# A change to a kernel

A Trainium2 kernel in raw Bass. Each change is traced through the code before it is run; then its result is given, and at the end why.

## The inputs

From the reference program:

~~~python
D_MODEL = 1024
BATCH = 1
SEQ = 256
DEPTH = 2
HEAD_DIM = 64
CONV_CH = 512
CONV_K = 3
FOX_HEADS = 8
FOX_WIDTH = FOX_HEADS * HEAD_DIM
EVEN_IN = 3 * CONV_CH + 3 * FOX_WIDTH + FOX_HEADS
Q_BLOCK = 128
NSA_GROUPS = 4
NSA_HPG = 4
NSA_HEADS = NSA_GROUPS * NSA_HPG
NSA_WIDTH = NSA_HEADS * HEAD_DIM
NSA_KV = NSA_GROUPS * HEAD_DIM
CMP_LEN = 32
CMP_STRIDE = 16
SLC_LEN = 64
SLC_TOPN = 16
WINDOW = 512
SLC_QCHUNK = 16
ODD_IN = NSA_WIDTH + 6 * NSA_KV + 3 * NSA_HEADS
REL_BUCKETS = 32
REL_MAX_DIST = 128
PEER_HEADS = 8
PEER_NKEYS = 128
PEER_EXPERTS = PEER_NKEYS * PEER_NKEYS
PEER_QDIM = 128
PEER_TOPK = 16
PEER_CHUNK = 128
N_EVEN = (DEPTH + 1) // 2
N_ODD = DEPTH // 2
EPS = 1e-6
NEG_INF = -1e30
FORCE_SCORE = 1e6
N_HEADS = D_MODEL // HEAD_DIM
SWA_Q_HEADS = N_HEADS // 2
SWA_KV_HEADS = max(1, SWA_Q_HEADS // 4)
MOBA_HEADS = N_HEADS - SWA_Q_HEADS
SWA_WIDTH = SWA_Q_HEADS * HEAD_DIM
SWA_KV_WIDTH = SWA_KV_HEADS * HEAD_DIM
MOBA_WIDTH = MOBA_HEADS * HEAD_DIM
def setup_inputs(seed=0):
    out = dict(first_inputs(seed))
    for name, value in second_inputs(seed + 1).items():
        if name != "x":
            out[name + "_2"] = value
    return out
def setup_inputs(seed=0):
    import zlib
    import numpy as np
    out = dict(_drawn_inputs(seed))
    spreads = {}
    factors = {'ada_b': 3.166,
     'even_q_g': 8.0,
     'even_k_g': 8.0,
     'odd_b_gate': 48.79,
     'odd_q_g': 8.0,
     'odd_k_g': 8.0,
     'odd_cmp_pos': 4.393,
     'ada_b_2': 2.764,
     'mix_b_in_2': 5.7,
     'attn_sinks_2': 4.736,
     'group_gain_2': 8.207,
     'rel_table': 4.234}
    for name, (base, spread) in spreads.items():
        noise = np.random.default_rng([zlib.crc32(name.encode()), seed]).standard_normal(out[name].shape)
        drawn = base * np.exp(spread * noise) if base else spread * noise
        out[name] = jnp.asarray(drawn.astype(out[name].dtype))
    for name, factor in factors.items():
        out[name] = (out[name] * factor).astype(out[name].dtype)
    return out
~~~

## The kernel

This version passes the check below. Parts that the changes do not touch are left out, as marked.

~~~python
import math
from contextlib import ExitStack
import numpy as np
import concourse.bass as bass
from concourse import mybir
F32 = mybir.dt.float32
F32R = mybir.dt.float32r
U32 = mybir.dt.uint32
ALU = mybir.AluOpType
ACT = mybir.ActivationFunctionType
AX = mybir.AxisListType
P = 128
S = 256
TT = S // P
D = 1024
KD = D // P
HD = 64
SCALE = HD ** -0.5
EPS = 1e-6
BIG = 1e30
FMAX = 3.0e38
UNIT = 1024
SLOTS = 4
FF = 2816
NF = FF // P
NE = 128
PH = 8
TOPK = 16
NCMP = 15
CMP_LEN = 32
GB = 4
# ... lines 32 to 39 stand in the diff
FIRST = 2 * KD
EARLY = 6 * KD
HYB_BANK = (1, 2, 4, 5, 6, 7, 1, 2)
ADA_FFN = EARLY + 96
NVEC = 30
TW = 384
_COLS = [("ident", P), ("ones", P), ("bd", P), ("iota", P), ("cmask", TW), ("rowmask", 1),
         ("adab", NVEC * KD), ("norm", 4 * KD), ("pre", 6 * KD), ("post", 6 * KD),
         ("convw", 12), ("bf", 1), ("fqg", 1), ("fkg", 1), ("nqg", 1), ("nkg", 3),
         ("pos", 2 * CMP_LEN), ("w2", 2 * P), ("keys", 2 * NE), ("bgate", 48),
         ("mixb", 2 * 13), ("gain", 2 * KD), ("sinks", 2 * 8)]
COL = {}
_at = 0
for _n, _w in _COLS:
    COL[_n] = (_at, _w)
    _at += _w
NPAR = _at
TAB = {"rel": (0, 16), "rel2": (16, 16), "hot": (32, 512), "mask": (544, 512), "mask2": (1056, 512)}
NTAB = 1568
MIX0_FILL = [(1,), (2,), (3, 4), (5,), (6, 7), (8,), (9, 10), (11,), ()]
MIX0_BANK = (0, 1, 6, 7)
MIX0_UNITS = 1 + 24 + 8
MIX1_UNITS = 15 + 6 + 8 + 8
MIX1_FILL = {0: (0,), 1: (1,), 2: (2,), 3: (3,), 4: (4,), 5: (5, 6), 6: (7,), 7: (8,), 8: (9,), 9: (10,), 10: (14, 11),
             11: (12, 15, 20), 12: (13, 21), 13: (22,), 14: (16, 23), 15: (24, 30), 16: (25,), 17: (26,), 18: (27,), 19: (31,)}
MIX1_COMPRESS = (4, 6, 8, 9, 10, 11, 12, 13)
MIX1_BLOCKS = [(1, 0), (1, 1), (2, 0), (2, 1), (0, 0), (0, 1), (1, 2), (2, 2), (0, 2), (1, 3), (2, 3), (0, 3)]
PIECE0 = 22
PEER_UNITS = 8 + 2 * NE
FFN_UNITS = 3 * NF
HYB_UNITS = 2 + 16 + 8
HYB_SPLIT = 12 + 8
PHASES = ["mix0", "peer0", "mix1", "peer1", "ffn0", "hyb0", "ffn1", "ffn2", "hyb1", "ffn3"]
_SIZE = {"mix0": MIX0_UNITS, "mix1": MIX1_UNITS, "peer": PEER_UNITS, "ffn": FFN_UNITS, "hyb": HYB_UNITS}
def phase_units(name):
    return _SIZE[name] if name in _SIZE else _SIZE[name[:-1]]
def program(nc, xT, par, tab, vrow, cond, ada, stream, outT, upto=None):
    phases = PHASES[:upto]
    start = {}
    units = 0
    for ph in phases:
        start[ph] = units
        units += phase_units(ph)
    att0 = {"mix0": 0, "mix1": 8, "hyb0": 8 + 48, "hyb1": 8 + 48 + 16}
    pair0 = {"mix0": 1, "mix1": 5, "hyb0": 13, "hyb1": 21}
    bias0 = {"hyb0": 0, "hyb1": 4}
    hn0 = {"mix0": 0, "mix1": 8}
    split0, nsplit = {}, 0
    for ph in PHASES:
# ... lines 89 to 101 left out
    with ExitStack() as ctx:
# ... lines 103 to 113 left out
        ps = [ctx.enter_context(nc.psum_tensor(f"ps{i}", [P, 512], F32)) for i in range(8)]
# ... lines 115 to 122 left out
        arena = sb("arena", [P, NE, S])
# ... lines 124 to 126 left out
        flat = arena[:].rearrange("p a b -> p (a b)")
# ... lines 128 to 199 left out
        hparts = over("hidden_parts", "arena", [P, 2, NF, S], sum_at)
# ... lines 201 to 218 left out
        gel = [ps[6 + k][:, 0:S] for k in range(2)]
# ... lines 220 to 227 left out
        og = over("gained_outputs", "arena", [P, 2, KD, S], og_at)
        ahi = over("expert_high", "pick", [P, 2, S])
# ... lines 230 to 282 left out
        o_read = sem("o_read")
        bias_in = [sem(f"bias_in{e}") for e in range(2)]
        kv_out = sem("kv_out")
        kv_raw = sem("kv_raw")
        blk_ready = sem("blk_ready")
        cmp_h = sem("cmp_h")
        cmp_mm = sem("cmp_mm")
        cmp_vc = sem("cmp_vc")
        y_part = sem("y_part")
        y_taken = sem("y_taken")
        gate_z = sem("gate_z")
        gate_s = sem("gate_s")
        gate_ready = sem("gate_ready")
        og_ready = sem("og_ready")
        og_low = sem("og_low")
        osq_ready = sem("osq_ready")
        og_sum = sem("og_sum")
        og_std = sem("og_std")
        y_mixed = sem("y_mixed")
        h_free = sem("h_free")
        y_bank = sem("y_bank")
        pq_ready = sem("pq_ready")
        ps_ready = sem("ps_ready")
        ps_read = sem("ps_read")
        gelu_ready = sem("gelu_ready")
        rexp_in = sem("rexp_in")
        rexp_out = sem("rexp_out")
        route_ready = sem("route_ready")
        routeT_ready = sem("routeT_ready")
        routeT_read = sem("routeT_read")
        column_ready = sem("column_ready")
        gates_split = sem("gates_split")
        ones_ready = sem("ones_ready")
        unit_mult = sem("unit_mult")
        x_saved = sem("x_saved")
        x_back = sem("x_back")
        hot_ready = sem("hot_ready")
        hot2_ready = sem("hot2_ready")
        g_ready = sem("g_ready")
        g_read = sem("g_read")
        out_done = sem("out_done")
        xhi_ready = sem("xhi_ready")
        xlo_ready = sem("xlo_ready")
        whi_ready = sem("whi_ready")
        wlo_ready = sem("wlo_ready")
        ahi_ready = sem("ahi_ready")
        alo_ready = sem("alo_ready")
        hhi_ready = sem("hhi_ready")
        hlo_ready = sem("hlo_ready")
# ... lines 332 to 337 stand in the diff
        def cmp_cols(tt):
            o = (1 - tt) * P + CMP_LEN - 1
            return slice(o, o + 16 * (NCMP - 1) + 1, 16)
        def full_cols(tt):
            return slice(0, P) if tt == 0 else slice(P, TW)
        mix1_insts = [dict(kind=kind, i=i, half=half, f=f, chunk=2 * i + half)
                      for kind, i in MIX1_BLOCKS for half in range(2) for f in range(2)]
        def slot_of(unit):
            return ring[:, unit % SLOTS, :].rearrange("p (k n) -> p k n", k=KD)
        def wait_unit(pe, unit, it=0, per=0):
            pe.wait_ge(loaded[unit % SLOTS], it * (per // SLOTS * 16) + 16 * (unit // SLOTS + 1))
        def parts_of(unit, n):
            return whi[:, n % 2, :], wlo[:, unit % SLOTS, :]
        def wait_used(eng, unit, it=0, per=0):
            eng.wait_ge(unit_done, it * per + unit + 1)
        def wait_alone(eng, semaphore, value):
            eng.wait_ge(semaphore, value)
            eng.sem_inc(passed, 1)
        block = ctx.enter_context(nc.Block())
        @block.sync
        def _(sp):
            sp.dma_start(cond_early, cond[0:1, 0:D].to_broadcast([P, D])).then_inc(c_in, 16)
            for k in range(FIRST // 2):
                sp.dma_start(ada_start[:, 2 * k:2 * k + 2, :],
                             ada[2 * k:2 * k + 2].rearrange("u p n -> p u n")).then_inc(ada_first[k], 16)
                if k == 1:
                    sp.dma_start(x[:], xT).then_inc(params_in, 16)
                if k == 3:
                    sp.dma_start(prm[:], par).then_inc(params_in, 16)
                    sp.dma_start(tabs[0:32, :], tab).then_inc(params_in, 16)
            for u in range(SLOTS):
                sp.dma_start(ring[:, u], stream[u]).then_inc(loaded[u], 16)
            rounds = units // SLOTS
            with sp.Fori(1, rounds) as i:
                for s in range(SLOTS):
                    sp.wait_ge(unit_done, i * SLOTS + (s - SLOTS + 1))
                    sp.dma_start(ring[:, s], stream[i * SLOTS + s]).then_inc(loaded[s], 16)
            for u in range(rounds * SLOTS, units):
                sp.wait_ge(unit_done, u - SLOTS + 1)
                sp.dma_start(ring[:, u % SLOTS], stream[u]).then_inc(loaded[u % SLOTS], 16)
            sp.wait_ge(x_ready, KD * len(phases))
            sp.dma_start(outT, x[:]).then_inc(out_done, 16)
            sp.wait_ge(out_done, 16)
        @block.tensor
        def _(pe):
            def products(out, unit, rhs, it=0, per=0, m=P, h_from=None, freed=None):
                w = slot_of(unit)
                wait_unit(pe, unit, it, per)
                for kt in range(KD):
# ... lines 387 to 512 left out
            def spread_t(unit, n, a, it, per, first, last):
                hi, lo = parts_of(unit, n)
                pe.wait_ge(whi_ready, it * per + (n + 1))
                pe.wait_ge(ahi_ready, it * per + (a + 1))
                for tt in range(TT):
                    toks = slice(tt * P, (tt + 1) * P)
                    for c, (act_part, w) in enumerate(((ahi, hi), (ahi, lo), (alo, hi))):
# ... lines 520 to 836 left out
            def peer(ph, l, u):
# ... lines 838 to 841 left out
                query(0)
                for hd in range(PH):
                    if hd + 1 < PH:
                        query(hd + 1)
                    pe.wait_ge(pq_ready, PH * l + hd + 1)
                    if hd >= 2:
                        pe.wait_ge(ps_read, PH * l + hd - 1)
                    for tt in range(TT):
                        for half in range(2):
                            rows_ = slice(half * HD, half * HD + HD)
                            mm = pe.matmul(ps[2 + 2 * (hd % 2) + half][:, tt * P:(tt + 1) * P],
                                           pq[rows_, hd % 2, tt * P:(tt + 1) * P], keys[rows_, :],
                                           start=True, stop=True)
                    mm.then_inc(ps_ready, 1)
                u += PH
                n = split0[ph] - NPLAIN
                for e in range(NPLAIN):
                    pe.wait_ge(gelu_ready, NE * l + e + 1)
                    products(ps[e % 2][:, 0:S], u + e, h, freed=h_free if e == NPLAIN - 1 else None)
                def expert(k, it=0, per=0):
                    pe.wait_ge(gelu_ready, it * per + (NE * l + k + 1))
                    products_split(ps[k % 2][:, 0:S], u + k, n + k, xhi, xlo, it, per)
                def expert_first(k):
                    out = ps[k % 2][:, 0:S]
                    hi, lo = (w.rearrange("p (k n) -> p k n", k=KD) for w in parts_of(u + k, n + k))
                    pe.wait_ge(gelu_ready, NE * l + k + 1)
                    pe.wait_ge(xhi_ready, xhi0[ph] + 4)
                    pe.wait_ge(wlo_ready, n + k + 1)
                    for kt in range(KD):
                        pe.matmul(out, hi[:, kt, :], xhi[:, kt, :], start=(kt == 0), stop=False)
                        pe.matmul(out, lo[:, kt, :], xhi[:, kt, :], start=False, stop=False)
                    for kt in range(KD):
                        if kt % 2 == 0:
                            pe.wait_ge(xlo_ready, xlo0[ph] + kt // 2 + 1)
                        mm = pe.matmul(out, hi[:, kt, :], xlo[:, kt, :], start=False, stop=(kt == KD - 1))
                    mm.then_inc(unit_done, 1)
                def gate(g, it=0, per=0):
                    pe.wait_ge(hot_ready, it * per + (S // 4 * l + g + 3))
                    pe.wait_ge(hot2_ready, it * per + (S // 4 * l + g + 1))
                    pe.wait_ge(g_read, it * per + (S // 4 * l + g + 3))
                    for t in range(4):
                        out = ps[4 + g % 2][:, t * NE:(t + 1) * NE]
                        pe.matmul(out, hot[:, g % 2, 2, t, :], hot[:, g % 2, 0, t, :], start=True, stop=False)
                        mm = pe.matmul(out, hot[:, g % 2, 2, t, :], hot[:, g % 2, 1, t, :], start=False, stop=True)
                    mm.then_inc(g_ready, 1)
                expert_first(NPLAIN)
                for k in range(NPLAIN + 1, NPLAIN + 4):
                    expert(k)
                with pe.Fori(0, (DIRECT - NPLAIN) // 4 - 1) as i:
# ... lines 891 to 897 stand in the diff
                                mm = pe.transpose(out[:, tt * P:(tt + 1) * P], r_out[:, tt, w, :], ident)
                        mm.then_inc(routeT_ready, 1)
                    expert(k)
                with pe.Fori(0, SINGLE // 4) as i:
                    for e in range(4):
                        expert(DIRECT + BEFORE + e, i, 4)
# ... lines 904 to 910 stand in the diff
                for k in range(4):
                    spread_t(u + k, n + k, a + k, 0, 0, k == 0, False)
                with pe.Fori(0, NE // 4 - 2) as i:
                    for k in range(4, 8):
                        spread_t(u + k, n + k, a + k, i, 4, False, False)
                for k in range(NE - 4, NE):
                    spread_t(u + k, n + k, a + k, 0, 0, False, k == NE - 1)
                for b in range(2):
                    pe.wait_ge(y_act, 2 * l + b + 1)
                    pe.wait_ge(y_dve, 2 * l + b + 1)
                    for k in range(4 * b, 4 * b + 4):
                        for tt in range(TT):
                            c0 = (k % 2) * S + tt * P
                            mm = pe.transpose(ps[k // 2][:, c0:c0 + P], ysb[:, tt, k * P:(k + 1) * P], ident)
                        if k % 2:
                            mm.then_inc(y_turned, 1)
            pe.wait_ge(params_in, 48)
            for ph in phases:
                after_normed = norm_no[ph] > 4
                if after_normed:
                    busy(4)
                    pe.wait_ge(std_ready, norm_no[ph])
                    busy(13)
                if ph != "peer1":
                    sum_squares(norm_no[ph], 2 if after_normed else 0)
                if ph != "mix0":
                    busy(13, ps[3] if after_normed else ps[4])
                if ph == "mix0":
                    pe.wait_ge(tab_ready, 1)
                    for a, name in enumerate(("rel", "rel2")):
                        c0, w = TAB[name]
                        h0 = TAB["hot"][0]
                        mm = pe.matmul(ps[2 + a][0:16, :], tabs[0:32, c0:c0 + w], tabs[0:32, h0:h0 + 512],
                                       start=True, stop=True)
                    mm.then_inc(tab_read, 1)
                u = start[ph]
                if ph == "mix0":
                    mix0(u)
                elif ph == "mix1":
                    mix1(u)
                elif ph.startswith("peer"):
                    peer(ph, int(ph[-1]), u)
                elif ph.startswith("ffn"):
                    ffn(ph, int(ph[-1]), u)
                else:
                    hyb(ph, int(ph[-1]), u)
                if norm_no[ph] >= 4:
                    sum_pairs(norm_no[ph] + 1)
        @block.scalar
        def _(act):
            def high(unit, n, it=0, per=0):
                hi, _ = parts_of(unit, n)
                wait_unit(act, unit, it, per)
                nc.scalar.copy(hi, ring[:, unit % SLOTS, :]).then_inc(whi_ready, 1)
# ... lines 965 to 967 left out
            def norm_in(no, ph):
# ... lines 969 to 979 left out
                elif ph.startswith("peer"):
                    have(ACT.Gelu_apprx_tanh)
# ... lines 982 to 1026 left out
            def turned(g, k, inst):
                act.wait_ge(t_ready, g + k + 1)
                if inst["kind"] == "cmp":
                    c = nc.scalar.copy(pt[0:NCMP, k % 2, 0:S], ps[6 + k % 2][0:NCMP, 0:S])
                else:
                    c = nc.scalar.copy(pt[:, k % 2, :], ps[6 + k % 2][:, 0:TW])
# ... lines 1033 to 1041 left out
            def mix0(u):
# ... lines 1043 to 1052 left out
                def values(r):
                    wait_used(act, u + r)
                    nc.scalar.copy(v_sb[:, 2 * r:2 * r + 2, :],
# ... lines 1056 to 1063 left out
                def conv(r):
# ... lines 1065 to 1067 left out
                    nc.scalar.copy(ccs, ps[(3 * r) % 2][:, 0:S]).then_inc(conv_c, 1)
# ... lines 1069 to 1079 left out
            def mix1(u):
# ... lines 1081 to 1087 left out
                for n in range(2):
                    wait_used(act, u + 8 + n)
                    nc.scalar.copy(v_sb[:, 2 * n:2 * n + 2, :],
# ... lines 1091 to 1103 left out
                def turned1(k):
                    act.wait_ge(t_ready, g + k + 1)
                    if mix1_insts[k]["kind"] == 0:
                        c = nc.scalar.copy(pt[0:NCMP, k % 2, 0:S], ps[4 + k % 3][0:NCMP, 0:S])
                    else:
                        c = nc.scalar.copy(pt[:, k % 2, :], ps[4 + k % 3][:, 0:TW])
                    c.then_inc(pt_ready, 1)
                def filled(j):
                    if j < 4:
                        wait_used(act, u + j)
                        nc.scalar.copy(kcv[:, j, :], ps[2 + j % 2][:, 0:S]).then_inc(kv_raw, 1)
                    elif j in (5, 7):
                        wait_used(act, u + j)
                        nc.scalar.copy(v_sb[:, j - 1:j + 1, :],
                                       ps[2 + j // 7][:, 0:S].rearrange("p (a b) -> p a b", a=2)).then_inc(kv_out, 1)
                    elif j in (9, 13):
                        wait_used(act, u + j)
                        nc.scalar.activation(chid[:, j // 13, 0:2 * NCMP], ps[7][:, 0:2 * NCMP],
                                             ACT.Gelu_apprx_tanh).then_inc(cmp_h, 1)
# ... lines 1123 to 1131 left out
                    elif j == 16:
                        act.wait_ge(cmp_mm, 2)
                        nc.scalar.copy(vc_sb[0:NCMP, :, :], ps[3][0:NCMP, 0:2 * P].rearrange("p (a b) -> p a b", a=2)).then_inc(cmp_vc, 1)
                    elif j in (23, 27):
# ... lines 1136 to 1138 left out
                        nc.scalar.copy(qs_all[:, 4 + 2 * p:6 + 2 * p, :], raw)
# ... lines 1140 to 1155 left out
            def hyb(ph, l, u):
                n = split0[ph]
                act.drain()
                for q in range(4):
                    nc.scalar.copy(xparts[:, 0, 2 * q:2 * q + 2, :], hT[:, 2 * q:2 * q + 2, :]).then_inc(xhi_ready, 1)
                high(u + 3, n)
                wait_used(act, u + 1)
                nc.scalar.copy(v_sb[:, 2:4, :], ps[2][:, 0:S].rearrange("p (a b) -> p a b", a=2)).then_inc(v_ready, 1)
                wait_used(act, u + 2)
                nc.scalar.copy(v_sb[:, 0:2, :], ps[0][:, 0:S].rearrange("p (a b) -> p a b", a=2)).then_inc(v_ready, 1)
# ... lines 1166 to 1176 left out
                for i in range(4):
# ... lines 1178 to 1193 left out
                    if i < 3:
                        wait_used(act, b + 3)
                        e = 4 * ((i + 1) % 2)
                        nc.scalar.copy(v_sb[:, e:e + 2, :], ps[0][:, 0:S].rearrange("p (a b) -> p a b", a=2)).then_inc(v_ready, 1)
# ... lines 1198 to 1208 left out
                for j in range(2, KD):
                    if j == 4:
                        act.wait_ge(og_sum, l + 1)
                        nc.scalar.activation(conv_t[:, :, :], ps[0][:].rearrange("p (a b) -> p a b", a=2), ACT.Sqrt, bias=eps,
                                             scale=1.0 / 512).then_inc(og_std, 1)
                    wait_used(act, u + j - 2)
                    high(u + j, n + j)
            def ffn(ph, no, u):
                n = split0[ph]
                if no == 0:
                    act.wait_ge(c_late_in, 16 * 3)
                    nc.scalar.activation(cond_ffn, cond_ffn, ACT.Silu).then_inc(c_ready, 1)
                with act.Fori(0, NF // 2) as i:
                    for e in range(2):
                        g, k = u + 2 * e, n + 2 * e
                        wait_used(act, g, i, 4)
                        high(g + 2, k + 2, i, 4)
                        nc.scalar.activation(sl[:, e, :], ps[2 * e][:, 0:S], ACT.Silu).then_inc(silu_ready, 1)
                        wait_used(act, g + 1, i, 4)
                        high(g + 3, k + 3, i, 4)
                        act.wait_ge(ffn_h, i * 2 + (NF * no + e + 3))
                        nc.scalar.copy(hparts[:, 0, i * 2 + e, :], hid[:, e, :]).then_inc(hhi_ready, 1)
                u, n = u + 2 * NF, n + 2 * NF
                with act.Fori(0, 5) as i:
                    for e in range(4):
                        wait_used(act, u + e, i, 4)
                        high(u + e + 2, n + e + 2, i, 4)
            def peer(ph, l, u):
                for hd in range(PH):
                    wait_used(act, u + hd)
                    if hd >= 2:
                        act.wait_ge(ps_ready, PH * l + hd - 1)
                    nc.scalar.copy(pq[:, hd % 2, :], ps[hd % 2][:, 0:S]).then_inc(pq_ready, 1)
                    act.wait_ge(ps_ready, PH * l + hd + 1)
                    for half in range(2):
                        c = nc.scalar.copy(score[:, :, 2 * hd + half, :],
                                           ps[2 + 2 * (hd % 2) + half][:, 0:S].rearrange("p (t n) -> p t n", t=TT))
                    c.then_inc(ps_read, 1)
                u += PH
                n = split0[ph] - NPLAIN
                act.wait_ge(x_saved, 16 * (l + 1))
                for q in range(4):
                    nc.scalar.copy(xhi[:, 2 * q:2 * q + 2, :], hT[:, 2 * q:2 * q + 2, :]).then_inc(xhi_ready, 1)
                def gelu(j):
                    wait_used(act, u + j)
                    if j >= NPLAIN - 2:
                        high(u + j + 2, n + j + 2)
                    nc.scalar.activation(arena[:, j, :], ps[j % 2][:, 0:S], ACT.Gelu_apprx_tanh).then_inc(gelu_ready, 1)
                def gelu_aside(j, it=0, per=0):
# ... lines 1258 to 1264 stand in the diff
                    for t in range(4):
                        nc.scalar.activation(hot[:, g % 2, 2, t, :], iota, ACT.Square, bias=oT4[:, 0, it + g // 4, g % 4, t:t + 1])
                    act.drain()
                    nc.scalar.activation(hot[:, g % 2, 2, :, :], hot_sq[:, g % 2, 2, :, :], ACT.Relu, bias=1.0,
                                         scale=-1.0).then_inc(hot2_ready, 1)
                for j in range(DIRECT):
                    gelu(j)
                    if j in EXP_AFTER:
                        tt = EXP_AFTER.index(j)
                        act.wait_ge(rexp_in, TT * l + tt + 1)
                        nc.scalar.activation(r_out[:, tt, 2, :], r_cv[:].rearrange("p g k -> p (g k)"), ACT.Exp).then_inc(rexp_out, 1)
# ... lines 1276 to 1302 stand in the diff
                    high(u + e + 2, n + e + 2)
                act.wait_ge(c_late_in, 16 * (l + 1))
                nc.scalar.activation(cond_late, cond_late, ACT.Silu).then_inc(c_ready, 1)
                with act.Fori(1, NE // 4 - 1) as i:
                    for e in range(4):
                        wait_used(act, u + e, i, 4)
                        activations_high(i * 4 + (e + 2), e % 2)
                        high(u + e + 2, n + e + 2, i, 4)
                for k in range(NE - 4, NE - 2):
                    wait_used(act, u + k)
                    activations_high(k + 2, k % 2)
                    high(u + k + 2, n + k + 2)
                nxt = next_ffn(ph)
                if nxt:
                    wait_used(act, u + NE - 2)
                    high(start[nxt], split0[nxt])
                wait_used(act, u + NE - 1)
                for b in range(2):
                    nc.scalar.copy(ysb[:, 0, b * 512:(b + 1) * 512], ps[4 + b][:]).then_inc(y_act, 1)
                if nxt:
                    high(start[nxt] + 1, split0[nxt] + 1)
            act.wait_ge(setup_done, 1)
            act.wait_ge(c_in, 16)
            nc.scalar.activation(cond_early, cond_early, ACT.Silu).then_inc(c_ready, 1)
            act.wait_ge(params_in, 48)
            for ph in phases:
                norm_in(norm_no[ph], ph)
                if ph == "mix0":
                    act.wait_ge(ada_read, 2)
                shift(ph, vec_of(ph))
                u = start[ph]
                if ph == "mix0":
                    mix0(u)
                elif ph == "mix1":
                    mix1(u)
                elif ph.startswith("peer"):
                    peer(ph, int(ph[-1]), u)
                elif ph.startswith("ffn"):
                    ffn(ph, int(ph[-1]), u)
                else:
                    hyb(ph, int(ph[-1]), u)
                if norm_no[ph] >= 4:
                    norm_out(norm_no[ph] + 1, ph, u + phase_units(ph) - 1)
        @block.vector
        def _(dve):
            V = nc.vector
            def low(unit, n, it=0, per=0):
                hi, lo = parts_of(unit, n)
                dve.wait_ge(whi_ready, it * per + (n + 1))
                V.tensor_tensor(out=lo, in0=ring[:, unit % SLOTS, :], in1=hi, op=ALU.subtract).then_inc(wlo_ready, 1)
# ... lines 1353 to 1370 left out
            def norm_in(ph, vec, gain):
                V.scalar_tensor_tensor(out=acol[:], in0=mods[:, vec + 1, :], scalar=1.0, in1=gain, op0=ALU.add, op1=ALU.mult)
                if ph.startswith("ffn"):
                    if ph == "ffn0":
                        low(start[ph], split0[ph])
                    low(start[ph] + 1, split0[ph] + 1)
# ... lines 1377 to 1400 left out
            def add_normed(ph, vec, post, factor):
                V.scalar_tensor_tensor(out=acol[:], in0=mods[:, vec + 2, :], scalar=factor, in1=post, op0=ALU.mult, op1=ALU.mult)
                nxt = next_ffn(ph)
                if nxt and ph.startswith("ffn"):
                    low(start[nxt], split0[nxt])
# ... lines 1406 to 1444 left out
            def normalize(g, k, inst):
# ... lines 1446 to 1452 left out
                for tt in range(TT):
# ... lines 1454 to 1457 left out
                    gate = inst["gate"][:, tt:tt + 1] if "gate" in inst else None
                    m = V.tensor_scalar(prob[:, b, cols], prob[:, b, cols], rinv[:, b, tt:tt + 1], gate, ALU.mult,
                                        ALU.bypass if gate is None else ALU.mult)
# ... lines 1461 to 1556 left out
            def mix1(u, vec):
# ... lines 1558 to 1592 left out
                def normalize1(k):
# ... lines 1594 to 1597 left out
                    for tt in range(TT):
                        cols = slice(tt * NCMP, (tt + 1) * NCMP) if inst["kind"] == 0 else full_cols(tt)
                        gate = g6[:, tt, inst["half"], inst["f"], inst["i"], inst["kind"]:inst["kind"] + 1]
                        m = V.tensor_scalar(prob3[b][:, cols], prob3[b][:, cols], rinv3[:, b, tt:tt + 1], gate, ALU.mult, ALU.mult)
# ... lines 1602 to 1636 left out
            def hyb(ph, l, u):
# ... lines 1638 to 1646 left out
                low(u + 3, n)
                wait_used(dve, u)
                project(ks[:, 1], ps[1], bcol[:, 4:5], 1.0)
                low(u + 4, n + 1)
                wait_used(dve, u + 3)
                project(qs[:, 0], ps[3], bcol[:, 0:1], -SCALE)
                low(u + 5, n + 2)
# ... lines 1654 to 1662 left out
                for i in range(4):
# ... lines 1664 to 1674 left out
                    low(b + 2, m + 2)
# ... lines 1676 to 1688 left out
                    low(b + 4 if i < 3 else b + 3, m + 3)
                    for k in range(2):
                        normalize(g, k, causal[k])
                    if i < 3:
                        low(b + 5, m + 4)
# ... lines 1694 to 1697 left out
                low(u + 2, n + 2)
                low(u + 3, n + 3)
# ... lines 1700 to 1703 left out
                low(u + 4, n + 4)
                lows = n
                for n in range(KD):
# ... lines 1707 to 1712 left out
                    if n < 3:
                        low(u + n + 5, lows + n + 5)
                    if n == 6 and next_ffn(ph):
                        low(start[next_ffn(ph)], split0[next_ffn(ph)])
                dve.drain()
            def ffn(ph, no, u):
                n = split0[ph]
                m = ADA_FFN + 32 * no
                for f in range(NF):
                    e = f % 2
                    g, k = u + 2 * f, n + 2 * f
                    low(g + 2, k + 2)
# ... lines 1725 to 1733 left out
                    low(g + 3, k + 3)
# ... lines 1735 to 1738 left out
                for f in range(NF - 2):
                    low(u + f + 2, n + f + 2)
# ... lines 1741 to 1743 left out
            def peer(ph, l, u):
# ... lines 1745 to 1747 left out
                def step():
# ... lines 1749 to 1753 left out
                    if steps[0] >= PLAIN_STEPS:
                        low(u + lows[0], n + lows[0])
# ... lines 1756 to 1809 left out
                    sv4 = r_sv.rearrange("p (h w) k -> p h w k", w=2)
                    for h in groups(PH, 3):
                        V.tensor_tensor(out=cand[:, h], in0=sv4[:, h, 0, :].unsqueeze(2).to_broadcast([P, TOPK, TOPK]),
                                        in1=sv4[:, h, 1, :].unsqueeze(1).to_broadcast([P, TOPK, TOPK]), op=ALU.add)
                    dve.drain()
                    cf = sc.rearrange("p g n -> p (g n)").rearrange("p (h c) -> p h c", h=PH)
                    for h in groups(PH, 3):
                        V.max(r_cv[:, h, 0:8], cf[:, h, :])
                    dve.drain()
                    for h in groups(PH, 3):
                        V.max_index(r_ci[:, h, 0:8], r_cv[:, h, 0:8], cf[:, h, :])
                    dve.drain()
                    for h in groups(PH, 3):
                        V.match_replace(cf[:, h, :], r_cv[:, h, 0:8], cf[:, h, :], -FMAX)
                    dve.drain()
                    for h in groups(PH, 3):
                        V.max(r_cv[:, h, 8:16], cf[:, h, :])
                    dve.drain()
                    for h in groups(PH, 3):
                        V.max_index(r_ci[:, h, 8:16], r_cv[:, h, 8:16], cf[:, h, :])
                    dve.drain()
                    cif = r_ci[:].rearrange("p h k -> p (h k)")
                    V.tensor_scalar(r_ab[:, 0, :], cif, 4, None, ALU.logical_shift_right)
                    V.tensor_scalar(r_ab[:, 1, :], cif, 15, None, ALU.bitwise_and)
                    V.tensor_copy(r_sum, r_cv[:, :, 0])
                    dve.drain()
                    V.tensor_copy(r_abf, r_ab[:])
                    V.tensor_tensor(out=r_cv, in0=r_cv, in1=r_sum.unsqueeze(2).to_broadcast([P, PH, TOPK]),
                                    op=ALU.subtract).then_inc(rexp_in, 1)
                    dve.drain()
                    assert tt == 0 or EXP_AFTER[tt] - 2 <= lows[0] <= EXP_AFTER[tt] + 3, (tt, lows[0])
                    si4 = r_sif.rearrange("p (h w) k -> p h w k", w=2)
                    for w in range(2):
                        for c in range(0, PH, 2):
                            k0 = c * TOPK
                            V.tensor_tensor(out=eq, in0=r_abf[:, w, k0:k0 + 2 * TOPK].unsqueeze(2).to_broadcast([P, 2 * TOPK, TOPK]),
                                            in1=iota[:, 0:TOPK].unsqueeze(1).to_broadcast([P, 2 * TOPK, TOPK]), op=ALU.is_equal)
                            dve.drain()
                            step()
                            for h in range(2):
                                part = eq[:, h * TOPK:(h + 1) * TOPK, :]
                                V.tensor_tensor(out=part, in0=part,
                                                in1=si4[:, c + h, w, :].unsqueeze(1).to_broadcast([P, TOPK, TOPK]), op=ALU.mult)
                            dve.drain()
                            V.tensor_reduce(r_out[:, tt, w, k0:k0 + 2 * TOPK], eq, AX.X, ALU.add)
                            dve.drain()
                            step()
                gates(1)
                while lows[0] < DIRECT + 2:
# ... lines 1859 to 1865 stand in the diff
                    a = arena[:].rearrange("p j (c b t) -> p j c b t", b=GB, t=4)[:, :, it + g // GB, g % GB, :]
                    V.tensor_tensor(out=a, in0=ps[4 + g % 2][:].rearrange("p (t j) -> p j t", t=4), in1=a,
                                    op=ALU.mult).then_inc(g_read, 1)
                def columns_hot(g, it=0, per=0):
                    dve.wait_ge(hot_ready, it * per + (S // 4 * l + g + 1))
                    V.tensor_tensor(out=hot_j[:, g % 2], in0=iota.unsqueeze(1).to_broadcast([P, 4, NE]),
                                    in1=route_j.rearrange("p (c b t) -> p c b t", b=GB, t=4)[:, it + g // GB, g % GB, :]
                                    .unsqueeze(2).to_broadcast([P, 4, NE]), op=ALU.is_equal).then_inc(column_ready, 1)
                dve.wait_ge(ones_ready, l + 1)
# ... lines 1875 to 1887 stand in the diff
                dve.drain()
                with dve.Fori(0, SINGLE // 4) as i:
                    for e in range(4):
                        weigh(e, i, 4)
                        low(u + DIRECT + BEFORE + e + 2, n + DIRECT + BEFORE + e + 2, i, 4)
                        columns_hot(e + 2, i, 4)
# ... lines 1894 to 1916 stand in the diff
                        activations_low(e + 2, a + e + 2)
                        low(u + e + 2, n + e + 2)
                    if e >= 8 and e % 5 in (0, 2):
                        if m == EARLY + 48 * l:
                            dve.wait_ge(c_ready, 2 + l)
                        ada_next(m, cond_late)
                        m += 1
                assert m == EARLY + 48 * (l + 1)
                wait_used(dve, u + NE - 1)
                for b in range(2):
                    V.tensor_copy(ysb[:, 1, b * 512:(b + 1) * 512], ps[6 + b][:]).then_inc(y_dve, 1)
            V.memset(eps, EPS)
            V.memset(small[:, 4:5], 0.0).then_inc(neg_ready, 2)
            V.memset(small[:, 5:6], 0.0).then_inc(ffn_h, 2)
            V.memset(small[:, 6:7], 0.0).then_inc(gelu_ready, 2)
            V.memset(small[:, 7:8], 0.0).then_inc(g_read, GB)
            V.memset(small[:, 3:4], 0.0).then_inc(hot_ready, 2)
            dve.sem_inc(unit_mult, 2)
            for semaphore in (hn_std, o_read):
                dve.sem_inc(semaphore, 1)
            dve.sem_inc(g_ready, 2)
            V.memset(small[:, 24:25], 0.0).then_inc(setup_done, 1)
            dve.wait_ge(c_ready, 1)
            for k in range(KD):
                ada_unit(0, k, k, cond_early)
            dve.wait_ge(params_in, 48)
            ada_take(0, 0)
            h0 = TAB["hot"][0]
            V.tensor_scalar(tabs[0:32, h0:h0 + 512], tabs[0:32, h0:h0 + 512], -1.0, None, ALU.mult).then_inc(tab_ready, 1)
            for k in range(KD):
                ada_unit(1, k, KD + k, cond_early)
                if k == 3:
                    dve.wait_ge(std_ready, 1)
                    V.reciprocal(stat[:, 1], stat[:, 0])
            ada_take(1, 1)
            dve.drain()
            for ph in phases:
                vec = vec_of(ph)
                if norm_no[ph] < 4:
                    gain = pc("norm", KD * norm_no[ph], KD)
                else:
                    gain = pc("pre", KD * ((norm_no[ph] - 4) // 2), KD)
                norm_in(ph, vec, gain)
                u = start[ph]
                if ph == "mix0":
                    mix0(u)
                elif ph == "mix1":
                    mix1(u, vec)
                elif ph.startswith("peer"):
# ... lines 1966 to 1976 left out
        def _(pool):
            G = nc.gpsimd
            def low(unit, n):
                hi, lo = parts_of(unit, n)
                pool.wait_ge(whi_ready, n + 1)
                G.tensor_tensor(out=lo, in0=ring[:, unit % SLOTS, :], in1=hi, op=ALU.subtract).then_inc(wlo_ready, 1)
# ... lines 1983 to 2034 left out
            def peer(ph, l):
                pool.wait_ge(x_ready, KD * phases.index(ph))
                pool.dma_start(x_home, x[:]).then_inc(x_saved, 16)
                for k in range(NPLAIN, NPLAIN + POOL_LOWS):
                    low(start[ph] + PH + k, split0[ph] + k - NPLAIN)
                G.memset(arena[:, DIRECT:NE, :], 1.0).then_inc(ones_ready, 1)
# ... lines 2041 to 2057 left out
                pool.wait_ge(g_read, S // 4 * (l + 1) + GB)
# ... lines 2059 to 2224 left out
~~~

## The check

Each version is built for the chip and then run in the instruction-level simulator with its race detector on. The run must end, and the outputs must be finite and agree with the reference within bounds. A version can fail by a data race, a semaphore race, a deadlock, NaN or inf, wrong values, a read of memory that it has not written, or a refusal by the build. The simulator fills memory that was never written with NaN and refuses most reads of bytes that still belong to an earlier tile. The race detector takes semaphore waits and drains, with what follows from them, as order. Queue order serves between TensorE's matmuls and transposes, except in the row-tile case below; on another engine it does not order a compute instruction's write after an earlier compute instruction's read, whatever the distance. It also counts as data races, when nothing orders them, two engines on one PSUM bank and 32-partition quadrant, reads included; two matmuls from different row tiles of one tiling mode into one bank and quadrant; and two Pool instructions in which different Q7 cores both read or both write the same 16 partitions, the cores being counted from each operand's start partition. A wait on an engine's compute instruction covers its earlier compute instructions. Most reads of SBUF or PSUM bytes last written under another tensor's name are refused, padding included.

## Change 1, to the kernel above

~~~diff
--- before.py
+++ after.py
@@ -32,8 +32,9 @@
 NPLAIN = 4
 POOL_LOWS = 28
 DIRECT = 56
-BEFORE = 8
+BEFORE = 6
 SINGLE = 60
+TAIL = 2
 NORM_STEP = 9
 PLAIN_STEPS = 62
 EXP_AFTER = (12, 41)
@@ -332,6 +333,8 @@
         y_act = sem("y_act")
         y_dve = sem("y_dve")
         y_turned = sem("y_turned")
+        def gel_of(j):
+            return gel[j % 2] if j < NE - TAIL else ps[2][:, j % 2 * S:(j % 2 + 1) * S]
         def next_ffn(ph):
             i = phases.index(ph) + 1
             return phases[i] if i < len(phases) and phases[i].startswith("ffn") else None
@@ -891,7 +894,7 @@
                     for e in range(4):
                         expert(NPLAIN + 4 + e, i, 4)
                 for k in range(DIRECT, DIRECT + BEFORE):
-                    if k == DIRECT + 4:
+                    if k == DIRECT + 2:
                         for tt in range(TT):
                             pe.wait_ge(route_ready, TT * l + tt + 1)
                             for w, out in enumerate((ps[4][:, 0:S], route_j, route_g)):
@@ -904,7 +907,8 @@
                         gate(e, i, 4)
                 for e in range(NE - DIRECT - BEFORE - SINGLE):
                     expert(DIRECT + BEFORE + SINGLE + e)
-                    gate(SINGLE + e)
+                    if SINGLE + e < S // 4:
+                        gate(SINGLE + e)
                 u += NE
                 n += NE
                 a = NE * l
@@ -1258,7 +1262,7 @@
                     wait_used(act, u + j, it, per)
                     high(u + j + 2, n + j + 2, it, per)
                     act.wait_ge(unit_mult, it * per + ((NE - DIRECT) * l + j - DIRECT + 1))
-                    nc.scalar.activation(gel[j % 2], ps[j % 2][:, 0:S], ACT.Gelu_apprx_tanh).then_inc(gelu_ready, 1)
+                    nc.scalar.activation(gel_of(j), ps[j % 2][:, 0:S], ACT.Gelu_apprx_tanh).then_inc(gelu_ready, 1)
                 oT4 = r_outT[:].rearrange("p w (c b t) -> p w c b t", b=GB, t=4)
                 def rows_hot(g, it=0, per=0):
                     act.wait_ge(g_ready, it * per + (S // 4 * l + g + 1))
@@ -1276,27 +1280,30 @@
                         have(ACT.Gelu_apprx_tanh)
                 for j in range(DIRECT, DIRECT + BEFORE):
                     gelu_aside(j)
-                    if j == DIRECT + 4:
+                    if j == DIRECT + 2:
                         act.wait_ge(routeT_read, l + 1)
                         rows_hot(0)
-                    if j == DIRECT + 5:
+                    if j == DIRECT + 3:
                         rows_hot(1)
                 with act.Fori(0, SINGLE // 4) as i:
                     for e in range(4):
                         gelu_aside(DIRECT + BEFORE + e, i, 4)
                         rows_hot(e + 2, i, 4)
+                def activations_high(j, slot):
+                    nc.scalar.copy(ahi[:, slot, :], arena[:, j, :]).then_inc(ahi_ready, 1)
                 for e in range(NE - DIRECT - BEFORE - SINGLE):
-                    gelu_aside(DIRECT + BEFORE + SINGLE + e)
+                    j = DIRECT + BEFORE + SINGLE + e
+                    if j == NE - TAIL:
+                        act.wait_ge(g_read, S // 4 * (l + 1) + GB)
+                    if j == NE - 1:
+                        for k in range(2):
+                            activations_high(k, k)
+                    gelu_aside(j)
                     if SINGLE + e + 2 < S // 4:
                         rows_hot(SINGLE + e + 2)
                 u += NE
                 n += NE
-                def activations_high(j, slot):
-                    nc.scalar.copy(ahi[:, slot, :], arena[:, j, :]).then_inc(ahi_ready, 1)
-                act.wait_ge(g_read, S // 4 * (l + 1) + GB)
                 act.wait_ge(unit_mult, (NE - DIRECT) * (l + 1) + 2)
-                for k in range(2):
-                    activations_high(k, k)
                 for e in range(4):
                     wait_used(act, u + e)
                     activations_high(e + 2, e % 2)
@@ -1859,7 +1866,7 @@
                     step()
                 def unit_times(j, it=0, per=0):
                     dve.wait_ge(gelu_ready, it * per + (NE * l + j + 3))
-                    V.tensor_tensor(out=arena[:, it * per + j, :], in0=gel[j % 2], in1=arena[:, it * per + j, :],
+                    V.tensor_tensor(out=arena[:, it * per + j, :], in0=gel_of(j), in1=arena[:, it * per + j, :],
                                     op=ALU.mult).then_inc(unit_mult, 1)
                 def weigh(g, it=0, per=0):
                     dve.wait_ge(g_ready, it * per + (S // 4 * l + g + 3))
@@ -1875,13 +1882,13 @@
                 for j in range(DIRECT, DIRECT + BEFORE):
                     low(u + j + 2, n + j + 2)
                     unit_times(j)
-                    if j == DIRECT + 2:
+                    if j == DIRECT:
                         dve.wait_ge(routeT_ready, l + 1)
                         V.tensor_scalar(r_outT[:, 0, :], ps[4][:, 0:S], -1.0, None, ALU.mult)
                         V.tensor_copy(gate_hi[:], route_g)
                         dve.drain()
                         V.tensor_copy(small[:, 61:62], r_outT[:, 0, 0:1]).then_inc(routeT_read, 1)
-                    if j == DIRECT + 3:
+                    if j == DIRECT + 1:
                         V.tensor_tensor(out=gate_lo[:], in0=route_g, in1=gate_h, op=ALU.subtract).then_inc(gates_split, 1)
                         for g in range(2):
                             columns_hot(g)
@@ -1894,23 +1901,28 @@
                         dve.drain()
                         unit_times(DIRECT + BEFORE + e, i, 4)
                         dve.drain()
-                for e in range(NE - DIRECT - BEFORE - SINGLE):
-                    weigh(SINGLE + e)
-                    low(u + DIRECT + BEFORE + SINGLE + e + 2, n + DIRECT + BEFORE + SINGLE + e + 2)
-                    if SINGLE + e + 2 < S // 4:
-                        columns_hot(SINGLE + e + 2)
-                    dve.drain()
-                    unit_times(DIRECT + BEFORE + SINGLE + e)
-                    dve.drain()
-                u += NE
-                n += NE
                 a = NE * l
                 def activations_low(j, k, it=0, per=0):
                     dve.wait_ge(ahi_ready, it * per + (k + 1))
                     V.tensor_tensor(out=alo[:, k % 2, :], in0=arena[:, j, :], in1=ahi[:, k % 2, :],
                                     op=ALU.subtract).then_inc(alo_ready, 1)
-                for k in range(2):
-                    activations_low(k, a + k)
+                for e in range(NE - DIRECT - BEFORE - SINGLE):
+                    j = DIRECT + BEFORE + SINGLE + e
+                    if SINGLE + e < S // 4:
+                        weigh(SINGLE + e)
+                    if j == NE - 1:
+                        for k in range(2):
+                            activations_low(k, a + k)
+                    else:
+                        low(u + j + 2, n + j + 2)
+                    if SINGLE + e + 2 < S // 4:
+                        columns_hot(SINGLE + e + 2)
+                    dve.drain()
+                    unit_times(j)
+                    dve.drain()
+                u += NE
+                n += NE
+                low(u + 1, n + 1)
                 m = EARLY + 48 * l
                 for e in range(NE):
                     if e + 2 < NE:
~~~

### Trace

1. The hunks in order.
- Constants: `BEFORE` 8 to 6, new `TAIL = 2`. The tail count `NE - DIRECT - BEFORE - SINGLE` goes from 4 to 6.
- `gel_of(j)`: `gel[j % 2]` (banks 6, 7) for j < 126, halves of `ps[2]` for j = 126, 127.
- TensorE: route transposes move to k = 58; `gate` is guarded to g < 64.
- ScalarE: `gelu_aside` writes `gel_of(j)`; `rows_hot(0)` and `rows_hot(1)` move to j = 58, 59; the `g_read` wait moves to j = 126; `activations_high(0, 1)` move before `gelu_aside(127)`.
- VectorE: `unit_times` reads `gel_of(j)`; the route reads move to j = 56, 57; the tail is guarded; `activations_low(0, 1)` move into j = 127; one `low` moves after the tail.

2. Counts, with l = 0. Experts 56..61 come first, the loop covers 62..121, the tail 122..127. Gates 0..59 fall in the loop and 60..63 in tail trips e = 0..3, so 64 remain. `rows_hot` and `columns_hot` run 0, 1, then 2..61, then 62, 63 (`SINGLE + e + 2 < 64` for e = 0, 1). Inside the loops `gel_of` receives j = 62..65, which give `gel[j % 2]`, and a step of 4 keeps the parity. All totals match the earlier ones.

3. Is there a cycle around the earlier route? TensorE transposes before `expert(58)`, after `expert(57)`. `expert(57)` needs `gelu_ready >= 58` (gelu 55, with the initial 2) and the low part of unit 57. VectorE at j = 56 issues `low(58)`, then `unit_times(56)` needing `gelu_ready >= 59`, then waits on `routeT_ready`. `gelu_aside(56)` needs unit 56 used and `unit_mult >= 1`, met by the initial 2. The low of unit 57 is issued before the loop (`lows[0] < DIRECT + 2`). ScalarE at j = 58 runs `gelu_aside(58)`: expert 58 needs `low(58)`, issued at j = 56, and `unit_mult >= 3` comes from `unit_times(56)`. Then `routeT_read` arrives from VectorE's j = 56. Every offset moved by the same 2, and each wait is met.

4. Is there a cycle in the tail? ScalarE at j = 126 waits `g_read >= 64 + 4 = 68`, which is `weigh(63)` at VectorE trip e = 3 (j = 125). That needs `gate(63)`, issued after `expert(125)`, which needs `gelu_ready >= 126` (gelu 123), `hot2_ready >= 64` (`rows_hot(63)`, ScalarE e = 1) and `g_read >= 66`. All precede ScalarE's j = 126. VectorE at j = 127 waits `ahi_ready` 1 and 2, given by ScalarE before `gelu_aside(127)` and after `gelu_aside(126)`, which needs `unit_mult >= 71`, i.e. `unit_times(124)`. The highs run: `gelu_aside(126)` issues high(128), `gelu_aside(127)` high(129). VectorE issues `low(128)` at j = 126, skips at j = 127, and issues `low(u + 1)` = unit 129 after `unit_times(127)`. The order of `wlo_ready` increments is unchanged. `gelu_aside(127)` needs expert 127, whose low came at j = 125. No wait depends on a later one.

5. The moved `activations_high(0)` and `(1)` read `arena[:, 0]` and `arena[:, 1]`. Writers: `gelu(0)`, `gelu(1)` on ScalarE and every `weigh(g)` on VectorE. The wait `g_read >= 68` at j = 126 covers `weigh(63)` and its predecessors. `unit_times` writes only rows 56 and above, so the `unit_mult` wait that now comes later is not needed for rows 0 and 1. `activations_low` follows the `ahi_ready` wait and the `dve.drain()` after `weigh(63)`. `ahi` lies over "pick"; which buffers share those bytes is left out. `hot`'s readers, the gates, are covered through `g_ready` and `g_read`, which reaches `gate(63)`.

6. The new bank 2 use. Both tail outputs land in one bank:
- j = 126: `ps[2][:, 0:256]`
- j = 127: `ps[2][:, 256:512]`

`ps[2]` is `[128, 512]` fp32, 2 KiB per partition, one bank; both halves span all four quadrants. Before the change, j and j + 1 alternated between banks 6 and 7. The question: is ScalarE's write for j = 127 ordered against VectorE's read for j = 126?

7. The waits, by number.
- VectorE `unit_times(126)`: `dve.wait_ge(gelu_ready, NE * l + j + 3)` = 129, gelu 126 done. It reads `ps[2][:, 0:256]` and raises `unit_mult`. With the initial 2, `unit_times(j)` brings it to j - 56 + 3, so 72 at j = 125 and 73 at j = 126.
- ScalarE `gelu_aside(127)`: `act.wait_ge(unit_mult, (NE - DIRECT) * l + j - DIRECT + 1)` = 72, which is `unit_times(125)`. That wait guards against j - 2, which suited alternating banks.

Does another wait of ScalarE reach `unit_times(126)`? `wait_used(act, u + 127)` is expert 127, which waits on `gelu_ready >= 128` (gelu 125) and on the low of unit 127, issued by VectorE at j = 125, before `unit_times(125)`. `high(129)` waits on `loaded`, whose DMA follows `unit_done` of unit 125. The `g_read` wait reaches `weigh(63)` at j = 125. None reaches VectorE's trip j = 126.

In the other direction, `unit_times(126)` waits for 129 only, and gelu 127 gives 130. Its preceding `low(128)` waits on `whi_ready` from high(128), issued inside `gelu_aside(126)`. The `ahi_ready` waits come in trip j = 127, after the read. So the ScalarE write of columns 256..511 and the VectorE read of columns 0..255 of bank 2 have no order either way. The Trainium skill, page "PSUM — Partial Sum Buffer", states that a ScalarE access and a VectorE access on the same bank and quadrant collide even on disjoint columns, and the check counts this pair as a data race.

8. Earlier places that could fail first. `route_j` and `route_g` are PSUM views whose definitions are left out. If either lies in bank 2, its readers `columns_hot(63)` (VectorE e = 1) and `gate_lo` precede `weigh(63)`, covered by the `g_read` wait before gelu 126. For banks 6 and 7: `spread_t` now may start once `ahi_ready` and high(128) arrive. `ahi_ready` 1 follows gelu 126, which follows `unit_times(124)`; the read of bank 7 by `unit_times(125)` is covered by `wlo_ready` of unit 128, issued after a drain, though `spread_t`'s wait on it stands in lines left out. Banks 4 and 5 are freed by `g_read >= 68`, carried through `ahi_ready`.

9. Legality. ScalarE writes fp32 to PSUM; `unit_times` keeps one PSUM input; `gel_of` is defined before use; no space is added. The build has nothing to refuse here.

10. Weighing. Counts and waits balance, so no deadlock or semaphore fault is expected. The unordered pair of step 7 on bank 2 is missing order on every schedule, first at the end of the expert pass of `peer0`. The forecast is a PSUM bank conflict reported as a data race between `gelu_aside(127)` and `unit_times(126)`.

Verdict before the run: it fails with a data race (chance of passing: 4 in 100).

### Result

The version failed with a data race.

~~~text
PsumBankConflict: PSUM bank conflict (core 0): Activation WRITE(ps2) and the earlier DVE READ(ps2) both use PSUM bank 2, partitions 0-31, and nothing orders them: the earlier instruction is DVE instruction #889 and engine Activation is only synchronized with DVE instructions through #887.
Prior Instruction I-12316 : DVE TensorTensor wait:S[gelu_ready]>=129 out=[dt.float32@arena_set+32256:[[32768, 128], [1, 256]]] in=[dt.float32@ps2_set:[[512, 128], [1, 256]], dt.float32@arena_set+32256:[[32768, 128], [1, 256]]] op=AluOpType.mult  update:S[unit_mult]++1
Current Instruction I-9014 : ACT Activation wait:S[unit_mult]>=72 out=[dt.float32@ps2_set+256:[[512, 128], [1, 256]]] in=[dt.float32@ps1_set:[[512, 128], [1, 256]], 0, 1, 0] func=ActivationFunctionType.Gelu_apprx_tanh  update:S[gelu_ready]++1
~~~

## Trying a fix

Step 7 found it: ScalarE's `unit_mult` wait of 72 reaches DVE #887, `unit_times(125)`, while #889, `unit_times(126)`, waiting for 129, reads the other half of `ps2`. The last write needs 73; one later count supplies that order without claiming another bank.

~~~diff
--- before.py
+++ after.py
@@ -1262,5 +1262,6 @@
                     wait_used(act, u + j, it, per)
                     high(u + j + 2, n + j + 2, it, per)
-                    act.wait_ge(unit_mult, it * per + ((NE - DIRECT) * l + j - DIRECT + 1))
+                    behind = 2 if j == NE - 1 else 1
+                    act.wait_ge(unit_mult, it * per + ((NE - DIRECT) * l + j - DIRECT + behind))
                     nc.scalar.activation(gel_of(j), ps[j % 2][:, 0:S], ACT.Gelu_apprx_tanh).then_inc(gelu_ready, 1)
                 oT4 = r_outT[:].rearrange("p w (c b t) -> p w c b t", b=GB, t=4)
~~~

Count 73 is `unit_times(126)`, so the write for 127 follows the read for 126. That read needs high(128) and gelu 126, both issued earlier by ScalarE, so no cycle arises; `unit_times(127)` still waits for gelu 127. Loop counts stay unchanged, and for l = 1 both sides rise by 72. The remaining risk is a second fault after this point, likely in the left-out lines of `spread_t` on banks 6 and 7 or in what shares "pick". Chance of passing: 88 in 100.

The patched version passed the check.

The run confirms that count 73 orders the last write behind the read of the other half, and that no cycle or second fault shows in this check; the patched version was not run on a chip. It cures the fault and keeps the whole change. It gives up the overlap of gelu 127 with `unit_times(126)`. The forecast's doubt about `spread_t` and "pick" rests on left-out lines, and no fault showed there.

## Why change 1 failed

The deciding rule is in the check and in the Trainium skill, page "PSUM — Partial Sum Buffer": two engines on one bank and quadrant collide even on disjoint columns. Before the change `gel[j % 2]` alternated banks 6 and 7, so a wait for j - 2 freed the bank written.

By that page a chip would be harmed when the two overlap: a collision error, and mostly wrong data in VectorE's read; a write that collided only with a read was measured to land intact.

The trace in hindsight. The forecast was right. Steps 6 and 7 decided it, and both hold. Steps 5 and 8 rested on left-out lines (what shares "pick" with `ahi`, where `route_j` and `route_g` lie, the `wlo_ready` wait in `spread_t`). The patched version changes only the `unit_mult` count of the last gelu, so those doubts, and the deadlock checks of steps 3 and 4, are settled for the simulator check only, and with that later wait in place. The trace named no second fault, and none showed.

To carry over. When a change moves alternating PSUM outputs into two halves of one bank, recount the waits written for j - 2: the writer of j must also be ordered against the other engine's read of j - 1, because collisions go by bank and quadrant, not by column.
